# A change to a kernel

A Trainium2 kernel in raw Bass. Each change is traced through the code before it is run; then its result is given, and at the end why.

## The inputs

From the reference program:

~~~python
D_MODEL = 1024
BATCH = 1
SEQ = 512
DEPTH = 1
DEC_BATCH = 8
DEC_SEQ = 8
PAST_LEN = 1024
PAGE_SIZE = 128
SSM_WIDTH = D_MODEL // 2
SSM_GROUP = 16
SSM_GROUPS = SSM_WIDTH // SSM_GROUP
SSM_STATE = 64
N_HEADS = 8
N_KV_HEADS = 2
Q_PER_KV = N_HEADS // N_KV_HEADS
HEAD_DIM = 64
ATTN_WIDTH = N_HEADS * HEAD_DIM
KV_WIDTH = N_KV_HEADS * HEAD_DIM
WINDOW = 128
ROPE_DIM = HEAD_DIM // 4
ROPE_THETA = 500000.0
SPLITS = [SSM_WIDTH, SSM_WIDTH + ATTN_WIDTH, SSM_WIDTH + ATTN_WIDTH + KV_WIDTH,
          SSM_WIDTH + ATTN_WIDTH + 2 * KV_WIDTH, SSM_WIDTH + ATTN_WIDTH + 2 * KV_WIDTH + D_MODEL]
IN_WIDTH = SSM_WIDTH + ATTN_WIDTH + 2 * KV_WIDTH + 2 * D_MODEL
PEER_HEADS = 8
PEER_KEYS = 128
PEER_EXPERTS = PEER_KEYS * PEER_KEYS
PEER_KEY_DIM = 128
PEER_HALF = PEER_KEY_DIM // 2
PEER_TOPK = 16
PEER_BLOCK = 128
ALPHA = (2.0 * DEPTH) ** 0.25
BETA = (8.0 * DEPTH) ** -0.25
LN_EPS = 1e-5
NEG_INF = -1e30
kernel_name = "hybrid_s5_swa_peer_deepnorm_step"
~~~

The reference program's inputs, by name, type and shape:

~~~text
x_prompt: float32 [1, 512, 1024]
x_sample: float32 [8, 8, 1024]
cache_k_win: float32 [1, 8, 128, 2, 64]
cache_v_win: float32 [1, 8, 128, 2, 64]
state_ssm_re: float32 [1, 8, 32, 64]
state_ssm_im: float32 [1, 8, 32, 64]
w_in: float32 [1, 1024, 3328]
b_in: float32 [1, 3328]
ssm_a_re: float32 [1, 32, 64]
ssm_a_im: float32 [1, 32, 64]
ssm_log_dt: float32 [1, 32]
ssm_b_re: float32 [1, 32, 64, 16]
ssm_b_im: float32 [1, 32, 64, 16]
ssm_c_re: float32 [1, 32, 16, 64]
ssm_c_im: float32 [1, 32, 16, 64]
ssm_d: float32 [1, 512]
w_glu: float32 [1, 512, 2048]
b_glu: float32 [1, 2048]
attn_sinks: float32 [1, 8]
w_attn_up: float32 [1, 512, 1024]
w_out: float32 [1, 1024, 1024]
ln1_g: float32 [1, 1024]
ln1_b: float32 [1, 1024]
peer_wq: float32 [1, 1024, 1024]
peer_k1: float32 [1, 8, 128, 64]
peer_k2: float32 [1, 8, 128, 64]
peer_u: float32 [1, 16384, 1024]
peer_v: float32 [1, 16384, 1024]
ln2_g: float32 [1, 1024]
ln2_b: float32 [1, 1024]
~~~

## The kernel

This version passes the check below. Parts that the changes do not touch are left out, as marked.

~~~python
import math
from contextlib import ExitStack
# ... lines 3 to 9 stand in the diff
SSM, G, GC, NS = 512, 32, 16, 64
# ... lines 11 to 16 stand in the diff
KT = DM // 128
ALPHA, EPS, NEG = 2.0 ** 0.25, 1e-5, -1e30
TILES = [(0, 64)] + [(64 + 128 * j, 128) for j in range(4)]
GROUPS = [[1, 0], [2, 3, 4]]
COLS = [(0, 192), (192, 384)]
FIRST = 24
REC_SPLIT = 18
ORDER = [1, 0, 2, 3, 4]
PIECES = 8
LATER_PIECES = 6
EARLY = 72
U_PLACES = ([0, 1, 2, 3, 4, 5, 10], [0, 1, 2, 3, 10, 11], [0, 1, 2, 3] + list(range(6, 12)))
V_PLACES = ([0, 1, 2, 3, 4, 5, 6, 7, 8], [0, 1, 2, 3, 4, 5], [0, 1, 2, 3, 4, 5] + list(range(9, 22)))
V_LAG = {1: 4, 0: 4, 2: 8, 3: 8, 4: 8}
GATE_LAG = 4
# ... lines 32 to 38 stand in the diff
SLOT, LANDING, IN_FLIGHT = 2.6, 4.0, 4
VECTOR_BEHIND = {"qkv": 2, "s": 1, "p": 1, "pv": 1, "merge": 2, "drain_wo": 1, "ln": 1}
DIAGS, LATE_DIAGS = 8, 16
STEP_SLOTS = 4
HALF_STEP = 2
CHOICES = {1: [(0, 2), (2, 4), (4, 8)], 2: [(0, 2), (2, 4), (4, 8)]}
AHEAD = 2
AHEAD_PLACES = 7
_SMALL = [("bu", 4), ("ident", 128), ("fold", 64), ("are", GP), ("aim", GP), ("ldt", GP), ("bb", 2 * GP * GC),
          ("cc", 2 * GP * GC), ("k12", NH * KEYS), ("maskp", 2 * WIN),
          ("h0", 2 * GP * NSEQ), ("dskip", G * GC), ("masks", 2 * (WIN + 64)), ("rope", 5 * ROPE), ("bgs", 8), ("bga", 8), ("bglu", 16),
          ("sinkp", NH), ("sinks", NKV), ("iota", TOPK), ("bqkv", 768)]
SM, _c = {}, 0
for _n, _w in _SMALL:
    SM[_n] = (_c, _c + _w)
    _c += _w
SMC = _c
def n_slots(t):
    return 64 if t == 0 else 128
def choices(t):
    return CHOICES.get(t, [(0, 4), (4, 8)])
def part_of(t, h):
    return next(p for p, (h0, h1) in enumerate(choices(t)) if h0 <= h < h1)
def chosen(t, p):
    return sum(len(choices(o)) for o in ORDER[:ORDER.index(t)]) + p + 1
def schedule():
    gates = lambda m: [("gs", 0, m), ("ga", 0, m)]
    s = [("tables",), ("u",), ("ut",), ("uc",), ("qkv", 0), ("ca", 0), ("qkv", 1), ("ca", 1), ("wt",),
         ("turn", 0), ("turn", 1), ("ws",), ("rec",), ("k", 0), ("k", 1),
         ("ss",)] + gates(0) + gates(1) + gates(2) + gates(3)
    s += [("pvs",), ("s", 0, 0), ("p", 0, 0)] + gates(4) + gates(5) + [("pt", 0, 0), ("pv", 0, 0), ("s", 0, 1), ("p", 0, 1)] + gates(6) + gates(7)
    s += [("pt", 0, 1), ("pv", 0, 1)] + [("ups", 0, m) for m in range(8)] + [("y", 0), ("y", 1), ("ht",)]
    s += [("merge", 0, m) for m in range(8)]
    wo = lambda t, hf: [("wo_last", t, hf), ("drain_wo", t, hf)]
    s += wo(1, 0) + wo(1, 1) + [("ln", 1), ("wo_last", 0, 0), ("xt", 1)] + [("wqf", h) for h in range(AHEAD)] + [("sc", 1, 0), ("wo_last", 0, 1)]
    s += [("top", 1, 0), ("top", 1, 1), ("choose", 1, 0), ("index", 1, 0), ("drain_wo", 0, 0), ("drain_wo", 0, 1), ("ln", 0), ("xt", 0)] + [("wql", h) for h in range(AHEAD)]
    s += [("wq", 0, 2), ("wq", 0, 3), ("sc", 1, 1)] + [("wq", 0, h) for h in range(4, 8)]
    first = [[("top", 1, 2)], [("top", 1, 3)], [("choose", 1, 1), ("sc", 1, 2)], [("index", 1, 1)]]
    first += [[("top", 1, h)] for h in range(4, 8)] + [[("choose", 1, 2)], [("index", 1, 2), ("sc", 0, 0)]]
    parts = [(j, kv) for j in range(1, 4) for kv in range(2)]
    attention = [[("qkv", 2)], [("qkv", 3)], [("qkv", 4)], [("turn", 2), ("turn", 3), ("turn", 4)], [("s", *parts[0])], [("p", *parts[0]), ("s", *parts[1])]]
    for n in range(1, len(parts)):
        attention.append([("pt", *parts[n - 1]), ("p", *parts[n])])
        attention.append([("pv", *parts[n - 1])] + ([("s", *parts[n + 1])] if n + 1 < len(parts) else []))
    attention += [[("pt", *parts[-1])], [("pv", *parts[-1])]]
    mix = [first[0], attention[0], first[1], first[2], attention[1], first[3]]
    first, attention = first[4:], attention[2:]
    for n, entry in enumerate(attention):
        mix.append(entry)
        if n < len(first):
            mix.append(first[n])
# ... lines 90 to 95 left out
    mix += [[("sc", 2, 0), ("sc", 2, 1)], [("wait",)]] + [[("top", 2, h)] for h in range(2)] + [[("choose", 2, 0)], [("index", 2, 0)]]
    tops = [[("top", 0, h)] for h in range(4)] + [[("choose", 0, 0), ("sc", 0, 1)], [("index", 0, 0)]]
    tops += [[("top", 0, h)] for h in range(4, 8)] + [[("choose", 0, 1)], [("index", 0, 1), ("fold",)]]
    cost = lambda entry: sum(sum(COST[i[0]]) for i in entry)
# ... lines 100 to 118 left out
    late = [[("top", 2, 2)], [("top", 2, 3), ("sc", 2, 2)], [("choose", 2, 1)], [("index", 2, 1)]]
    late += [[("top", 2, h)] for h in range(4, 8)] + [[("choose", 2, 2)], [("index", 2, 2)]]
    for t in ORDER[2:]:
        s.append(("banks", t))
        nxt = [("sc", t + 1, 0), ("sc", t + 1, 1)] + [("top", t + 1, h) for h in range(4)] + [("choose", t + 1, 0), ("index", t + 1, 0)]
        nxt += [("top", t + 1, h) for h in range(4, 8)] + [("choose", t + 1, 1), ("index", t + 1, 1)]
# ... lines 125 to 147 left out
def half_steps_behind(items, lag):
    out, held, begun, between = [], [], False, False
    for item in items:
        begun = begun or item[0] == "peer"
        if begun and item[0] in lag:
# ... lines 153 to 170 left out
def rows_on_vector(items):
    steps = [(t, c) for t in ORDER[:2] for c in range(n_slots(t) // HALF_STEP)]
    load = []
    for engine, order in enumerate((half_steps_behind(items, VECTOR_BEHIND), mixer_first(items))):
        sums, n = [0.0] * (len(steps) + 1), -1 + engine
        for item in order:
# ... lines 177 to 180 left out
            elif n >= engine:
                sums[min(n, len(steps))] += COST.get(item[0], (0, 0))[engine]
        load.append(sums)
    out, vector, tensor, came, done = set(), 0.0, 0.0, 0.0, []
    for n, (t, c) in enumerate(steps):
# ... lines 186 to 190 left out
        for k in range(max(0, ready), ready + HALF_STEP + (STEP_SLOTS if last else 0)):
            if k and vector + V_BY_VECTOR < tensor + V_BY_TENSOR:
                out.add((t, k))
# ... lines 194 to 200 left out
def item_jobs(item):
# ... lines 202 to 225 left out
    if k == "pt":
        return [(("pt", *a, i), "A", []) for i in range(2)]
# ... lines 228 to 247 left out
    if k == "sc":
        return [(("sc", a[0], side, a[1]), "S", []) for side in range(2)]
# ... lines 250 to 252 left out
class Plan:
    def __init__(self):
        self.items = schedule()
        self.on_vector = rows_on_vector(self.items)
        self.filled, self.drained, self.before, self.bank = {}, {}, {}, {}
        self.passed, self.index, self.pieces, self.last_use = {}, {}, [], {}
        scores = self.items.index(("sc", ORDER[0], 0))
        scores_read = 0
        last, n, counts, turn, kinds = {}, 0, {"D": 0, "A": 0, "S": 0, "P": 0}, 0, {}
        for at, item in enumerate(self.items):
            kinds[item[0]] = kinds.get(item[0], 0) + 1
            self.index[item] = kinds[item[0]]
            for key, who, pieces in item_jobs(item):
                if key[0] == "po":
                    bank = 6 + key[2]
                elif key[0] == "sc":
# ... lines 269 to 283 left out
            if item[0] == "top" and item[2] + 1 == choices(item[1])[part_of(*item[1:])][1]:
                scores_read += 2
            self.passed[item] = (n, counts["D"], counts["A"], scores_read)
def hybrid_step(nc, io):
# ... lines 288 to 298 left out
    with ctx:
# ... lines 300 to 315 left out
        def s(name, *dims):
            a, b = SM[name]
            v = small[:, a:b]
            if len(dims) == 2:
                v = v.rearrange("p (a b) -> p a b", a=dims[0])
            if len(dims) == 3:
                v = v.rearrange("p (a b c) -> p a b c", a=dims[0], b=dims[1])
            return v
        def view(at, *dims):
            v = R[:, at:at + math.prod(dims)]
            if len(dims) == 2:
                v = v.rearrange("p (a b) -> p a b", a=dims[0])
            if len(dims) == 3:
                v = v.rearrange("p (a b c) -> p a b c", a=dims[0], b=dims[1])
            if len(dims) == 4:
                v = v.rearrange("p (a b c d) -> p a b c d", a=dims[0], b=dims[1], c=dims[2])
            return v
# ... lines 333 to 349 left out
        qTg = [early[:, 1024:1536].rearrange("p (h n) -> p h n", h=4), view(26240, 4, 384)]
        oTg = [view(4352, 4, 192), view(26240, 4, 384)]
        kT, rt = view(31008, TOK), view(31584, 4, 10, 8)
        Pg, Psm = [view(2304, 4, 2 * WIN), view(27776, 4, 2 * WIN), wring[:, 7, :].rearrange("p (a b) -> p a b", a=4)], view(2304, 4, WIN + 64)
        def P_of(j, kv):
            return Pg[(2 if kv else 1) if j else 0]
        PTg = [view(3328, 2, 4, 128), view(28800, 2, 4, 128)]
        kc, vc = view(23296, NSEQ, WIN), view(23296 + 1024, NSEQ, WIN)
        sg = view(11008, 2, 8, 192)
        gateg = [view(2304, 2, 1, 192), view(23936, 2, 3, 384)]
        partg = [view(2688, 2, 192), view(30848, 2, 384)]
        mTg = [view(23296, KT, 192), view(27776, KT, 384)]
        q2P0, q2B = view(23296, NH, WIN), view(23936, NH, 384)
        def q2T(t, h):
            if t > 1:
                return q2B[:, h, rel(t):rel(t) + TILES[t][1]]
            if t == 1 and h < AHEAD:
                return view(2304 + 128 * h, 128)
            if t == 1 and h > 4:
                return view(25472 + 128 * (h - 5), 128)
            return q2P0[:, h, :] if t else hgT[:, h // 2, 64 * (h % 2):64 * (h % 2) + 64]
        ln1, ln2 = view(11008, 2, DM), view(18176, 2, DM)
        x1 = [view(a, DM) for a in (0, 1024, 15104, 16128, 17152)]
        early_rows = [view(15104 + 1024 * i, DM) for i in range(5)]
        ring_u = [view(5888 + 1024 * i, DM) for i in range(4)] + early_rows[0:2] + [wring[:, i, :] for i in (0, 1, 2, 3, 6, 7)]
        ring_v = [view(a, DM) for a in (9984, 20224, 21248, 22272)] + [disc[:, 0:DM], small[:, SM["h0"][0]:SM["h0"][0] + DM]] + \
                 early_rows[2:5] + [wring[:, 4 + i, :] for i in range(2)] + [view(27008 + 1024 * i, DM) for i in range(4)] + \
                 [xT[:, :, :].rearrange("p a b -> p (a b)")[:, DM * i:DM * i + DM] for i in range(4)] + \
                 [hgT[:, :, :].rearrange("p a b -> p (a b)")[:, DM * i:DM * i + DM] for i in range(2)] + [view(11008, DM)]
        late_place = [view(23936 + 1024 * i, 1024) for i in range(2)]
        def weights(p):
            return wring[:, slot_of[p], :] if slot_of[p] < PIECES else late_place[slot_of[p] - PIECES - AHEAD] if p[0] else \
# ... lines 382 to 394 stand in the diff
        pos = view(4800, NH, TOPK).bitcast(U32)
        pos2 = view(4928, 2, NH * TOPK).bitcast(U32)
        idx, idxf = view(5184, 2, 128).bitcast(U32), view(5440, 64).bitcast(U32)
        first_banks = ctx.enter_context(nc.psum_tensor("first_banks", [128, 1024], F32))
        bank = [first_banks[:, 512 * i:512 * i + 512] for i in range(2)]
        bank += [ctx.enter_context(nc.psum_tensor(f"bank{i}", [128, 512], F32)) for i in range(2, 8)]
        filled = sem("bank_filled")
        drained = {"D": sem("bank_drained_by_vector"), "A": sem("bank_drained_by_scalar"), "S": sem("scores_read_by_vector"),
                   "P": sem("row_sums_read_by_vector")}
        w_here = [sem(f"weights_in_slot{i}") for i in range(PIECES + AHEAD + 2)]
        small_in, xT_in, caches_in, x_in, ln_in = (sem(n) for n in ("small_in", "xT_in", "caches_in", "x_in", "ln_in"))
        tables_in = sem("ssm_parameters_in")
        xT2_in, x2_in, ln2_in = sem("xT2_in"), sem("x2_in"), sem("ln2_in")
        vstep, astep, pstep = sem("vector_step"), sem("scalar_step"), sem("gpsimd_step")
        tables_ready = sem("ssm_tables_ready")
        toep_zero = sem("toeplitz_zeroed")
        kernel_ready = sem("impulse_response_ready")
        toep_in = sem("toeplitz_placed")
        states_ready, later_states = sem("chunk_states_ready"), sem("later_chunk_states_ready")
        roped = sem("rotary_done")
        scored = sem("scores_masked")
        expd_s = sem("exponentials_ready")
        inverse_s = sem("inverse_sums_ready")
        probs = sem("probabilities_ready")
        sig = sem("gates_ready")
        merged = sem("merged_part_ready")
        var_s, std_s = sem("variance_ready"), sem("deviation_ready")
        x1_s = sem("x1_tile_ready")
        x1_banks = sem("x1_tile_in_first_banks")
        sc_s, sce_s = sem("top_scores_ready"), sem("top_exponentials_ready")
        idx_s = sem("expert_indices_ready")
        fold_in = sem("folded_sample_in")
# ... lines 427 to 433 left out
        def wait_item(eng, item):
            f, d, a, sc = plan.passed[item]
# ... lines 436 to 438 left out
            if sc:
                eng.wait_ge(drained["S"], sc)
# ... lines 441 to 451 left out
        class Ring:
            def __init__(self, places):
                self.place, self.nth, self.before, holds = [], [], [], {}
                for q in range(len(on_dve)):
                    part, first = (0, 0) if q < EARLY else (1, EARLY) if q < slot_base[2] else (2, slot_base[2])
                    p = places[part][(q - first) % len(places[part])]
# ... lines 458 to 463 left out
        for q in range(len(on_dve)):
            if not on_dve[q]:
                first = slot_base[2] - sum(on_dve[:slot_base[2]])
                d = len(diag_at)
                at = d % DIAGS if d < first else (d - first) % LATE_DIAGS
# ... lines 469 to 474 left out
        def _(sp):
            xv = io["xT"].rearrange("(k p) n -> p k n", p=128)
            sp.dma_start(xT[:, :, 0:192], xv[:, :, 0:192]).then_inc(xT_in, 16)
            for i, p in enumerate(pieces):
# ... lines 479 to 486 left out
                if p == (1, "gs", 5):
                    wait_item(sp, ("sc", 0, 1))
# ... lines 489 to 499 left out
        def _(pool):
# ... lines 501 to 515 left out
            for c in range(FIRST, CH):
# ... lines 517 to 519 left out
                nc.gpsimd.tensor_tensor(p1, p1, Wst[:, :, :, c], ALU.add).then_inc(pstep, 1)
                pool.wait_ge(pstep, steps + 3)
                last = nc.gpsimd.tensor_tensor(H[:, :, :, c + 1], p1, p2, ALU.add)
# ... lines 523 to 530 left out
            nc.gpsimd.tensor_tensor(st1, H[:, :, :, 0:NSEQ], a8[:, 0].unsqueeze(3).broadcast_to([128, 2, GP, NSEQ]), ALU.mult).then_inc(pstep, 1)
            nc.gpsimd.tensor_tensor(st2, H[:, 1::-1, :, 0:NSEQ], a8[:, 1].unsqueeze(3).broadcast_to([128, 2, GP, NSEQ]),
                                    ALU.mult).then_inc(pstep, 1)
            pool.wait_ge(pstep, steps + 3)
            nc.gpsimd.tensor_tensor(st1, st1, st2, ALU.add).then_inc(pstep, 1)
            pool.wait_ge(pstep, steps + 4)
            nc.gpsimd.tensor_tensor(fin[:, :, :, 1:1 + NSEQ], st1, Wst[:, :, :, 0:NSEQ], ALU.add).then_inc(later_states, 1)
# ... lines 538 to 545 left out
            def place(q):
                t = next(t for t in ORDER[::-1] if slot_base[t] <= q)
                return t, q - slot_base[t], idxf if t == 0 else idx[:, ORDER.index(t) % 2, :]
            def u_row(q):
# ... lines 550 to 554 left out
                for p, (h0, h1) in enumerate(choices(t)):
                    if t and k == TOPK * h0:
# ... lines 557 to 561 left out
                elif u_at.place[q] == 11:
                    pool.wait_ge(filled, plan.filled[("pt", 3, 1, 1)])
                pool.indirect_dma_start(ring_u[u_at.place[q]], None, io["pu"],
                                        bass.IndirectOffsetOnAxis(ind[:, k:k + 1], 0)).then_inc(g_u[u_at.place[q]], 16)
            def v_row(q):
# ... lines 567 to 571 left out
                elif v_at.place[q] in (19, 20):
                    pool.wait_ge(filled, plan.filled[("sc", 0, 1, 1)])
# ... lines 574 to 577 left out
            for t in ORDER:
                first, end = slot_base[t], slot_base[t] + n_slots(t)
                for q in range(first, end):
                    u_row(q)
                    if q - V_LAG[t] >= first:
# ... lines 583 to 586 left out
        def _(pe):
# ... lines 588 to 742 left out
            def do_pt(j, kv):
                P = P_of(j, kv)
                pe.wait_ge(probs, 1 + plan.index[("s", j, kv)])
                for i in range(2):
                    b = enter(("pt", j, kv, i))
# ... lines 748 to 750 left out
            def do_pv(j, kv):
                PT = PTg[group(j + 1)]
                b = enter(("o", j, kv))
                after(("pt", j, kv, 1))
# ... lines 755 to 832 left out
            def do_sc(t, i):
# ... lines 834 to 837 left out
                k12 = s("k12", NH, KEYS)
                sides = [(enter(("sc", t, side, i)), slice(64 * side, 64 * side + 64)) for side in range(2)]
# ... lines 840 to 866 left out
                    pe.wait_ge(v_used_d, by_dve[slot_base[t] + n_slots(t) - 1])
                    for hf in range(2):
                        last = mm(bank[6 + hf][0:TILES[t][1], :], s("fold") if t == 0 else ident, acc[:, 512 * hf:512 * hf + 512],
                                  start=False, stop=True)
                    last.then_inc(v_used, 1)
            here = {"u": do_u, "ut": do_ut, "uc": do_uc, "wt": do_wt, "k": do_k, "ws": do_ws, "y": do_y, "ht": do_ht, "qkv": do_qkv,
                    "turn": do_turn, "ss": do_ss, "pvs": do_pvs, "s": do_s, "pt": do_pt, "pv": do_pv, "gs": do_gs, "ga": do_ga, "ups": do_ups, "merge": do_merge,
                    "wo": do_wo, "wo_last": do_wo_last, "xt": do_xt, "wq": do_wq, "wqf": do_wqf, "wql": do_wql, "sc": do_sc, "peer": do_peer, "last": do_last}
            for item in mixer_first(plan.items):
                if item[0] in here:
                    here[item[0]](*item[1:])
        @block.vector
        def _(dve):
            V = nc.vector
            steps = [0]
            def step(ins):
                steps[0] += 1
                ins.then_inc(vstep, 1)
                dve.wait_ge(vstep, steps[0])
            def drain(key, ins):
                who, n = plan.drained[key]
                ins.then_inc(drained[who], 1)
                dve.wait_ge(drained[who], n)
            def full(key):
                dve.wait_ge(filled, plan.filled[key])
                return bank[plan.bank[key]]
            def cmul(out, x, y, t1, t2):
                n = x.shape[2]
                step(V.tensor_tensor(t1, x, y[:, 0:1, :].broadcast_to([128, 2, n]), ALU.mult))
                step(V.tensor_tensor(t2, x[:, 1::-1, :], y[:, 1:2, :].broadcast_to([128, 2, n]), ALU.mult))
                step(V.tensor_tensor(out[:, 0, :], t1[:, 0, :], t2[:, 0, :], ALU.subtract))
                step(V.tensor_tensor(out[:, 1, :], t1[:, 1, :], t2[:, 1, :], ALU.add))
# ... lines 899 to 904 stand in the diff
                step(V.tensor_copy(a_[:, 0, :], s("are")))
                step(V.tensor_copy(a_[:, 1, :], s("aim")))
                step(V.scalar_tensor_tensor(out=w, in0=a_, scalar=1.0 / 256, in1=cx[:, 7, 0:1, :].broadcast_to([128, 2, GP]),
                                            op0=ALU.mult, op1=ALU.mult))
                step(V.tensor_scalar(T, w, 1.0 / 8, None, ALU.mult))
                step(V.tensor_scalar(T[:, 0, :], T[:, 0, :], 1.0, None, ALU.add))
                for k in range(7, 0, -1):
                    step(V.tensor_scalar(wk, w, 1.0 / k, None, ALU.mult))
                    cmul(T, wk, T, ta, tb)
                    if k > 1:
                        step(V.tensor_scalar(T[:, 0, :], T[:, 0, :], 1.0, None, ALU.add))
                step(V.tensor_copy(E, T))
                for _ in range(8):
                    step(V.tensor_copy(wk, E))
                    step(V.tensor_scalar(wk[:, 0, :], wk[:, 0, :], 2.0, None, ALU.add))
                    cmul(E, wk, E, ta, tb)
                step(V.tensor_tensor(ta, a_, a_, ALU.mult))
                step(V.tensor_tensor(tb[:, 0, :], ta[:, 0, :], ta[:, 1, :], ALU.add))
                step(V.reciprocal(tb[:, 1, :], tb[:, 0, :]))
                step(V.tensor_tensor(wk, a_, tb[:, 1:2, :].broadcast_to([128, 2, GP]), ALU.mult))
                step(V.tensor_scalar(wk[:, 1, :], wk[:, 1, :], -1.0, None, ALU.mult))
                cmul(num, E, wk, ta, tb)
                small1 = T1.rearrange("p a b c -> p (a b c)")[:, 0:256].rearrange("p (g c) -> p g c", c=GC)
                small2 = T2.rearrange("p a b c -> p (a b c)")[:, 0:256].rearrange("p (g c) -> p g c", c=GC)
                def over_c(x):
                    return x.unsqueeze(2).broadcast_to([128, GP, GC])
                step(V.tensor_tensor(small1, bb[:, 0], over_c(num[:, 0, :]), ALU.mult))
                step(V.tensor_tensor(small2, bb[:, 1], over_c(num[:, 1, :]), ALU.mult))
                step(V.tensor_tensor(Bb[:, 0], small1, small2, ALU.subtract))
                step(V.tensor_tensor(small1, bb[:, 0], over_c(num[:, 1, :]), ALU.mult))
                step(V.tensor_tensor(small2, bb[:, 1], over_c(num[:, 0, :]), ALU.mult))
                step(V.tensor_tensor(Bb[:, 1], small1, small2, ALU.add))
                step(V.memset(pw[:, 0, :, 0], 1.0))
                step(V.memset(pw[:, 1, :, 0], 0.0))
                step(V.tensor_scalar(pw[:, 0, :, 1], E[:, 0, :], 1.0, None, ALU.add))
# ... lines 940 to 942 left out
                step(V.tensor_copy(a8[:, 0], pw[:, 0:1, :, 8].broadcast_to([128, 2, GP])))
                step(V.tensor_scalar(a8[:, 1, 0, :], pw[:, 1, :, 8], -1.0, None, ALU.mult))
                step(V.tensor_copy(a8[:, 1, 1, :], pw[:, 1, :, 8]))
            def outer(out0, out1, x, powers, hf, n, sign):
                g = slice(8 * hf, 8 * hf + 8)
                t1, t2 = T1[:, :, 0:n, :], T2[:, :, 0:n, :]
                X = [x[:, r, g, :].unsqueeze(2).broadcast_to([128, 8, n, GC]) for r in range(2)]
                Q = [powers[r][:, g, :].unsqueeze(3).broadcast_to([128, 8, n, GC]) for r in range(2)]
                step(V.tensor_tensor(t1, X[0], Q[0], ALU.mult))
                step(V.tensor_tensor(t2, X[1], Q[1], ALU.mult))
                step(V.tensor_tensor(out0[:, g], t1, t2, ALU.subtract))
                step(V.tensor_tensor(t1, X[0], Q[1], ALU.mult))
                step(V.tensor_tensor(t2, X[1], Q[0], ALU.mult))
                if sign > 0:
                    return V.tensor_tensor(out1[:, g], t1, t2, ALU.add)
                return V.scalar_tensor_tensor(out=out1[:, g], in0=t1, scalar=-1.0, in1=t2, op0=ALU.mult, op1=ALU.subtract)
# ... lines 959 to 969 left out
            def do_k(hf):
# ... lines 971 to 973 left out
                step(V.tensor_tensor(eye_d[0:GC], s("dskip", G, GC)[0:GC], ident[0:GC, 0:GC].unsqueeze(1).broadcast_to([GC, G, GC]), ALU.mult))
                V.tensor_tensor(Kt[0:GC, :, 0, :], Kt[0:GC, :, 0, :], eye_d[0:GC], ALU.add).then_inc(kernel_ready, 1)
# ... lines 976 to 978 left out
            def recur(c0, c1):
                for c in range(c0, c1):
                    step(V.tensor_tensor(ta, H[:, :, :, c], a8[:, 0], ALU.mult))
                    step(V.tensor_tensor(tb, H[:, 1::-1, :, c], a8[:, 1], ALU.mult))
                    step(V.tensor_tensor(ta, ta, Wst[:, :, :, c], ALU.add))
                    ins = V.tensor_tensor(H[:, :, :, c + 1], ta, tb, ALU.add)
# ... lines 985 to 989 left out
            def do_qkv(t):
# ... lines 991 to 994 left out
                drain(("q", t), V.tensor_tensor(z[0:tn, 0:512], b[0:tn, :], s("bqkv")[0:tn, 0:512], ALU.add))
                b = full(("kv", t))
                drain(("kv", t), V.tensor_tensor(z[0:tn, 512:768], b[0:tn, 0:256], s("bqkv")[0:tn, 512:768], ALU.add))
                hd = z[0:tn, 0:640].rearrange("p (h d) -> p h d", d=HD)
                lo, hi = hd[:, :, 0:8], hd[:, :, 8:16]
                cos, sin = (rope[0:tn, t, r, :].unsqueeze(1).broadcast_to([tn, 10, 8]) for r in range(2))
# ... lines 1001 to 1004 left out
                step(V.tensor_tensor(lo, rt[0:tn, 0], rt[0:tn, 1], ALU.subtract))
                V.tensor_tensor(hi, rt[0:tn, 2], rt[0:tn, 3], ALU.add).then_inc(roped, 1)
                dve.wait_ge(roped, plan.index[("qkv", t)])
            def softmax_begin(scores, sink, width, st):
                mx, ex = (stat[:, 8 * i:8 * i + width] for i in range(2))
                step(V.tensor_reduce(mx, scores, AX, ALU.max))
                step(V.tensor_tensor(mx, mx, sink, ALU.max))
                step(V.tensor_tensor(ex, sink, mx, ALU.subtract))
                V.tensor_scalar(mx, mx, -1.0, None, ALU.mult).then_inc(scored, 1)
            def softmax_end(n, scores, width, st):
                ex, sm, rs = (stat[:, 8 * i:8 * i + width] for i in range(1, 4))
                dve.wait_ge(expd_s, n)
                step(V.tensor_reduce(sm, scores, AX, ALU.add))
                step(V.tensor_tensor(sm, sm, ex, ALU.add))
# ... lines 1019 to 1021 left out
            def do_ss():
                for kv in range(2):
                    for hf in range(2):
                        b = full(("ss", kv, hf))
                        drain(("ss", kv, hf), V.scalar_tensor_tensor(out=Psm[:, 2 * kv + hf, :], in0=b[:, 0:WIN + 64], scalar=HD ** -0.5,
                                                                     in1=masks[:, hf, :], op0=ALU.mult, op1=ALU.add))
                sk = stat[:, 60:64]
                step(V.tensor_copy(sk.rearrange("p (a b) -> p a b", a=2), s("sinks").unsqueeze(2).broadcast_to([128, 2, 2])))
# ... lines 1030 to 1039 left out
            def do_s(j, kv):
                P = P_of(j, kv)
                for hf in range(2):
                    b = full(("s", j, kv, hf))
                    if hf == 0:
                        dve.wait_ge(filled, plan.filled[("pt", j - 1, kv, 1) if j > 1 else ("pt", 0, 0, 1) if kv and not j else ("spn",)])
                    o = P[:, 2 * hf:2 * hf + 2, :]
                    if j == 0:
                        step(V.memset(o[:, :, 0:128], NEG))
                        drain(("s", j, kv, hf), V.scalar_tensor_tensor(
                            out=o[:, :, 128:256], in0=b[:, :].rearrange("p (a n) -> p a n", a=2)[:, :, 128:256], scalar=HD ** -0.5,
                            in1=maskp[:, 128:256].unsqueeze(1).broadcast_to([128, 2, 128]), op0=ALU.mult, op1=ALU.add))
                    else:
                        drain(("s", j, kv, hf), V.scalar_tensor_tensor(
                            out=o, in0=b[:, :].rearrange("p (a n) -> p a n", a=2), scalar=HD ** -0.5,
                            in1=maskp.unsqueeze(1).broadcast_to([128, 2, 256]), op0=ALU.mult, op1=ALU.add))
# ... lines 1056 to 1067 left out
            def do_merge(g, m):
# ... lines 1069 to 1076 left out
                half = V.scalar_tensor_tensor(out=q[:, 0], in0=b[:, 0:cn], scalar=s("bglu")[:, m:m + 1], in1=gt[:, 2 if g else 0],
                                              op0=ALU.add, op1=ALU.mult)
                if g == 0:
                    step(half)
                    step(V.tensor_tensor(q[:, 0], q[:, 0], s_gate, ALU.mult))
                    drain(("gl", g, m), V.tensor_tensor(mTg[g][:, m, :], q[:, 0], a_gate, ALU.add))
                    return
                drain(("gl", g, m), half)
                step(V.tensor_tensor(q[:, 0], q[:, 0], s_gate, ALU.mult))
                b = full(("up", g, m))
                step(V.tensor_tensor(q[:, 1], b[:, 0:cn], a_gate, ALU.mult))
                drain(("up", g, m), V.tensor_tensor(mTg[g][:, m, :], q[:, 0], q[:, 1], ALU.add))
            norms = [0]
            def layer_norm(out, r, tn, ln, halves=None):
                norms[0] += 1
                st, mv = stat[0:tn, 64:76], stat[0:tn, 76:78]
                for hf in range(2):
                    step(V.bn_stats(st[:, 6 * hf:6 * hf + 6], r[:, 512 * hf:512 * hf + 512]))
                step(V.bn_aggr(mv, st))
                V.tensor_scalar(stat[0:tn, 78:79], mv[:, 1:2], EPS, None, ALU.add).then_inc(var_s, 1)
                dve.wait_ge(std_s, norms[0])
                step(V.reciprocal(stat[0:tn, 78:79], stat[0:tn, 79:80]))
                for hf in range(2) if halves else ():
                    a = slice(512 * hf, 512 * hf + 512)
                    step(V.scalar_tensor_tensor(out=r[:, a], in0=r[:, a], scalar=mv[:, 0:1], in1=ln[0:tn, 0, a], op0=ALU.subtract, op1=ALU.mult))
                    V.scalar_tensor_tensor(out=out[:, a], in0=r[:, a], scalar=stat[0:tn, 78:79], in1=ln[0:tn, 1, a],
                                           op0=ALU.mult, op1=ALU.add).then_inc(halves, 1)
                if halves:
                    return
                step(V.scalar_tensor_tensor(out=r, in0=r, scalar=mv[:, 0:1], in1=ln[0:tn, 0, :], op0=ALU.subtract, op1=ALU.mult))
                return V.scalar_tensor_tensor(out=out, in0=r, scalar=stat[0:tn, 78:79], in1=ln[0:tn, 1, :], op0=ALU.mult, op1=ALU.add)
            def wo_half(t, hf):
                tn, half = TILES[t][1], slice(512 * hf, 512 * hf + 512)
                b = full(("wo", t, hf))
# ... lines 1111 to 1116 stand in the diff
                dve.wait_ge(ln_in, 16)
                tn = TILES[t][1]
                layer_norm(x1[t][0:tn, :], x1[t][0:tn, :], tn, ln1).then_inc(x1_s, 1)
                dve.wait_ge(x1_s, plan.index[("ln", t)])
            def top_keys(t, h):
                tn = TILES[t][1]
                def begun(ins):
                    steps[0] += 1
                    ins.then_inc(vstep, 1)
                    return steps[0]
                def done_with(n):
                    dve.wait_ge(vstep, n)
                sides, part = range(2), part_of(t, h)
                h0, h1 = choices(t)[part]
                sc = [full(("sc", t, side, part))[0:tn, 128 * (h - h0):128 * (h - h0) + 128] for side in sides]
                va, vb = ([v16[0:tn, side, h, c:c + 8] for side in sides] for c in (0, 8))
                ia, ib = ([i16[0:tn, side, h, c:c + 8] for side in sides] for c in (0, 8))
                left = [scr[0:tn, 128 * side:128 * side + 128] for side in sides]
                best = [begun(V.max(out=va[side], in_=sc[side])) for side in sides]
                for side in sides:
                    done_with(best[side])
                    begun(V.max_index(out=ia[side], in_max=va[side], in_values=sc[side]))
                out = []
                for side in sides:
                    ins = V.match_replace(out=left[side], in_to_replace=va[side], in_values=sc[side], imm_value=-3.0e38)
                    if h == h1 - 1:
                        ins.then_inc(drained["S"], 1)
                    else:
                        out.append(begun(ins))
                next_best = []
                for side in sides:
                    if h == h1 - 1:
                        dve.wait_ge(drained["S"], plan.drained[("sc", t, side, part)][1])
                    else:
                        done_with(out[side])
                    next_best.append(begun(V.max(out=vb[side], in_=left[side])))
# ... lines 1153 to 1164 stand in the diff
                done_with(replaced)
                step(V.max(out=top[0:tn, h, 8:16], in_=rest))
                step(V.max_index(out=pos[0:tn, h, 8:16], in_max=top[0:tn, h, 8:16], in_values=rest))
            def lookup(t, part, side):
# ... lines 1169 to 1181 stand in the diff
                nh, heads, half = h1 - h0, slice(h0, h1), slice(TOPK * h0, TOPK * h1)
# ... lines 1183 to 1202 stand in the diff
                step(V.reciprocal(rs, sm))
                V.tensor_tensor(gt, gt, rs.unsqueeze(2).broadcast_to([tn, nh, TOPK]), ALU.mult).then_inc(idx_s, 1)
                dve.wait_ge(idx_s, chosen(t, part))
            def do_top(t, h):
                top_keys(t, h)
            def groups_to(t, c):
                return slot_base[t] // STEP_SLOTS + c + 1
            def gated(t, c):
                n = ORDER.index(t)
                gt = gtf if t == 0 else gts[:, n % 2, :]
                dve.wait_ge(act_s, groups_to(t, c))
                k = slice(STEP_SLOTS * c, STEP_SLOTS * c + STEP_SLOTS)
                V.tensor_tensor(aact[:, n % 2, k], hact[:, n % 2, k], gt[:, k], ALU.mult).then_inc(a_s, 1)
            def add_row(t, k):
                n, q = ORDER.index(t), slot_base[t] + k
                if not on_dve[q]:
                    return
                dve.wait_ge(a_s, groups_to(t, k // STEP_SLOTS))
                dve.wait_ge(g_v[v_at.place[q]], 16 * v_at.nth[q])
                if t > 1 and not any(on_dve[slot_base[t]:q]):
                    step(V.tensor_scalar(acc, x1[t], ALPHA, None, ALU.mult))
                if t < 2 and not any(on_dve[slot_base[t]:q]):
                    if n:
                        dve.wait_ge(v_used, by_pe[slot_base[t] - 1] + 1)
                    V.tensor_scalar(acc, ring_v[v_at.place[q]], aact[:, n % 2, k:k + 1], None, ALU.mult).then_inc(v_used_d, 1)
                else:
                    if by_dve[q] > 1:
                        dve.wait_ge(v_used_d, by_dve[q] - 1)
                    V.scalar_tensor_tensor(out=acc, in0=ring_v[v_at.place[q]], scalar=aact[:, n % 2, k:k + 1], in1=acc,
                                           op0=ALU.mult, op1=ALU.add).then_inc(v_used_d, 1)
            def do_peer(t, c):
# ... lines 1234 to 1238 left out
                for k in range(HALF_STEP * c, HALF_STEP * c + HALF_STEP):
                    q = base + k
                    dve.wait_ge(g_u[u_at.place[q]], 16 * u_at.nth[q])
                    V.tensor_tensor_reduce(out=ring_u[u_at.place[q]], in0=ring_u[u_at.place[q]], in1=first_banks[:, :] if t > 1 else x1[t], scale=1.0, scalar=0.0,
                                           op0=ALU.mult, op1=ALU.add, accum_out=hdot[:, n % 2, k:k + 1]).then_inc(dots, 1)
# ... lines 1244 to 1254 left out
            def do_final(t):
# ... lines 1256 to 1258 left out
                for hf in range(2):
                    half = slice(512 * hf, 512 * hf + 512)
                    if t == ORDER[-1]:
                        dve.wait_ge(v_used_d, by_dve[-1])
                        drain(("po", t, hf), V.tensor_tensor(x1[t][0:tn, half], acc[:, half], bank[6 + hf][0:tn, :], ALU.add))
                        continue
                    drain(("po", t, hf), V.scalar_tensor_tensor(out=x1[t][0:tn, half], in0=x1[t][0:tn, half], scalar=ALPHA,
                                                                in1=bank[6 + hf][0:tn, :], op0=ALU.mult, op1=ALU.add))
# ... lines 1267 to 1270 left out
            here = {"tables": do_tables, "ca": do_ca, "k": do_k, "rec": do_rec, "qkv": do_qkv, "ss": do_ss, "pvs": do_pvs,
                    "s": do_s, "p": do_p, "pv": do_pv, "ups": do_ups, "merge": do_merge, "drain_wo": do_drain_wo, "ln": do_ln, "top": do_top, "choose": do_choose,
# ... lines 1273 to 1278 left out
        def _(act):
            S = nc.scalar
            steps = [0]
            def step(ins):
                steps[0] += 1
                ins.then_inc(astep, 1)
                act.wait_ge(astep, steps[0])
# ... lines 1286 to 1390 left out
            def do_pt(j, kv):
                n, PT = plan.items.index(("pt", j, kv)), PTg[group(j + 1)]
                act.wait_ge(filled, max(plan.filled[k] for k in (("so",), *[("o", *i[1:]) for i in plan.items[:n] if i[0] == "pv"])))
                for i in range(2):
                    b = full(("pt", j, kv, i))
                    drain(("pt", j, kv, i), copy(PT[:, i].rearrange("p a b -> p (a b)"), b[:, :]))
# ... lines 1397 to 1445 left out
            def do_choose(t, part):
                n, tn = ORDER.index(t), TILES[t][1]
                h0, h1 = choices(t)[part]
                half = slice(TOPK * h0, TOPK * h1)
                act.wait_ge(sc_s, chosen(t, part))
                S.activation(gts[0:tn, n % 2, half], gts[0:tn, n % 2, half], ACT.Exp).then_inc(sce_s, 1)
            def do_banks(t):
                f, d, a, sc = plan.passed[("banks", t)]
# ... lines 1454 to 1456 left out
                for hf in range(2):
                    half = slice(512 * hf, 512 * hf + 512)
                    copy(bank[hf], x1[t][:, half]).then_inc(x1_banks, 1)
            def do_fold():
                n = ORDER.index(0)
                act.wait_ge(idx_s, chosen(0, 1))
                act.dma_start(idxf[0:64, :], idx[0:64, n % 2, 0:64]).then_inc(fold_in, 16)
                act.dma_start(idxf[64:128, :], idx[0:64, n % 2, 64:128]).then_inc(fold_in, 16)
# ... lines 1465 to 1506 left out
            here = {"tables": do_tables, "u": do_u, "ut": do_ut, "uc": do_uc, "wt": do_wt, "k": do_k, "ws": do_ws, "y": do_y, "ht": do_ht,
                    "turn": do_turn, "ss": do_ss, "pvs": do_pvs, "s": do_s, "p": do_p, "pt": do_pt, "gs": do_gs, "ga": do_ga, "merge": do_merge,
                    "ln": do_ln, "xt": do_xt, "wq": do_wq, "wqf": do_wqf, "wql": do_wql, "choose": do_choose, "fold": do_fold, "banks": do_banks, "peer": do_peer, "last": do_last,
                    "final": do_final}
            for item in half_steps_behind(plan.items, {"turn": 1, "s": 1, "p": 1, "pt": 1, "gs": 1, "ga": 1, "merge": 1, "ln": 1, "xt": 1, "wq": 1}):
# ... lines 1512 to 1519 left out
def packed_inputs(I):
# ... lines 1521 to 1526 left out
    wq = wq.reshape(DM, NH, HD)[:, order].reshape(DM, 512)
    bq = bq.reshape(NH, HD)[order].reshape(512)
    kmaj = lambda w: w.reshape(-1, 128, w.shape[1]).transpose(1, 0, 2)
    wu, wq, wkv, wgs, wga = (kmaj(w) for w in (wu, wq, wkv, wgs, wga))
    glu, up = kmaj(f("w_glu")), kmaj(f("w_attn_up").reshape(NH, HD, DM)[order].reshape(512, DM))
# ... lines 1532 to 1539 left out
    def pairs(a):
        a = a.reshape(GP, 2, NS, *a.shape[2:])
        return np.moveaxis(a, 0, 2).reshape(128, GP, *a.shape[3:])
    freqs = np.float32(500000.0) ** (-np.arange(0, ROPE, 2, dtype=np.float32) / np.float32(ROPE))
    pos = np.concatenate([np.tile(PAST + np.arange(STEP), NSEQ), np.arange(SEQ)]).astype(np.float32)
    ang = (pos[:, None] * freqs[None, :]).astype(np.float32)
    tab = np.stack([np.cos(ang.astype(np.float64)), np.sin(ang.astype(np.float64))], 1).astype(np.float32)
    rope = np.zeros((128, 5, 2, 8), np.float32)
    for t, (t0, tn) in enumerate(TILES):
        rope[:tn, t] = tab[t0:t0 + tn]
    q, k = np.arange(128)[:, None], np.arange(256)[None, :]
    maskp = np.where((128 + q - k >= 0) & (128 + q - k < WIN), 0.0, NEG).astype(np.float32)
    masks = np.full((128, 2, WIN + 64), NEG, np.float32)
    row = np.arange(128)
    for hf in range(2):
# ... lines 1555 to 1558 left out
    rep = lambda v: np.broadcast_to(v, (128, v.size))
    per = lambda v: v.reshape(-1, 128).T
# ... lines 1561 to 1563 left out
    dsk = np.zeros((128, G * GC), np.float32)
    parts = {
        "ident": np.eye(128, dtype=np.float32), "fold": np.tile(np.eye(64, dtype=np.float32), (2, 1)),
        "are": pairs(f("ssm_a_re")), "aim": pairs(f("ssm_a_im")),
        "ldt": pairs(np.broadcast_to(f("ssm_log_dt")[:, None], (G, NS))),
        "bb": np.stack([pairs(f("ssm_b_re")), pairs(f("ssm_b_im"))], 1),
        "cc": np.stack([pairs(f("ssm_c_re").transpose(0, 2, 1)), pairs(f("ssm_c_im").transpose(0, 2, 1))], 1),
        "k12": np.concatenate([f("peer_k1").transpose(2, 0, 1), f("peer_k2").transpose(2, 0, 1)]),
        "maskp": maskp, "masks": masks, "rope": rope, "h0": np.stack([pairs(re), pairs(im)], 1),
        "bu": per(bu), "bgs": per(bgs), "bga": per(bga), "bglu": per(f("b_glu")),
        "sinkp": rep(sinks), "sinks": sink_rows, "dskip": rep(f("ssm_d")), "iota": rep(np.arange(TOPK, dtype=np.float32)),
# ... lines 1575 to 1602 left out
~~~

## The check

Each version is built for the chip and then run in the instruction-level simulator with its race detector on. The run must end, and the outputs must be finite and agree with the reference within bounds. A version can fail by a data race, a semaphore race, a deadlock, NaN or inf, wrong values, a read of memory that it has not written, or a refusal by the build. The simulator fills memory that was never written with NaN and refuses most reads of bytes that still belong to an earlier tile.

## Change 1, to the kernel above

~~~diff
--- before.py
+++ after.py
@@ -3,7 +3,7 @@
 import numpy as np
 import concourse.bass as bass
 from concourse import mybir
-F32, U32 = mybir.dt.float32, mybir.dt.uint32
+F32, U32, I32 = mybir.dt.float32, mybir.dt.uint32, mybir.dt.int32
 ALU, ACT = mybir.AluOpType, mybir.ActivationFunctionType
 AX = mybir.AxisListType.X
 DM, SEQ, NSEQ, STEP, PAST = 1024, 512, 8, 8, 1024
@@ -11,6 +11,8 @@
 NH, NKV, HD, WIN, ROPE = 8, 2, 64, 128, 16
 HP = NH // NKV
 NE, KEYS, TOPK, HALF = 16384, 128, 16, 64
+WIDE, NARROW = 4, 3
+PAIRS = WIDE * TOPK + (TOPK - WIDE) * NARROW
 TOK = NSEQ * STEP + SEQ
 CH = TOK // STEP
 GP = G // 2
@@ -32,7 +34,7 @@
 LAST_BY_VECTOR = 8
 SPREAD = 184
 CHOSEN_FROM, CHOSEN_TO = 50, 112
-COST = {"top": (5.0, 0), "choose": (4.6, 0), "index": (5.0, 0), "sc": (0, 2.5), "s": (4.1, 1.0), "p": (2.8, 0), "pt": (0, 1.4),
+COST = {"top": (4.3, 0), "choose": (3.9, 0), "index": (3.9, 0), "sc": (0, 2.5), "s": (4.1, 1.0), "p": (2.8, 0), "pt": (0, 1.4),
         "pv": (0.4, 1.6), "qkv": (2.4, 10.3), "turn": (0, 1.2), "gs": (0, 5.5), "ga": (0, 5.5), "merge": (2.2, 8.2), "wo": (0, 3.5), "wo_last": (0, 7.0), "drain_wo": (0.7, 0),
         "ln": (6.2, 0), "xt": (0, 1.3), "wq": (0.3, 5.5), "fold": (0, 0), "wait": (4.0, 0), "final": (7.0, 0)}
 DOT, V_BY_VECTOR, V_BY_TENSOR = 1.31, 1.29, 1.95
@@ -382,13 +384,14 @@
                 ring_v[AHEAD_PLACES + slot_of[p] - PIECES]
         diagonal = [small[:, SM["bb"][0] + 128 * i:SM["bb"][0] + 128 * i + 128] for i in range(DIAGS)] + \
                    [view(12032 + 128 * i, 128) for i in range(LATE_DIAGS - DIAGS)]
-        cand = view(13056, TOPK, TOPK)
-        eq = view(13056, NH * TOPK // 2, TOPK)
+        cand = view(13056, PAIRS)
+        eq = view(13056, NH * TOPK // 2, TOPK).bitcast(I32)
         acc = view(14080, DM)
         scr = view(2048, 256)
         v16, i16f = view(2304, 2, NH, TOPK), view(2560, 2, NH, TOPK)
         top = view(2816, NH, TOPK)
-        posf, ef = view(2944, 2, NH * TOPK), view(3200, 2, NH * TOPK)
+        posf, ef = view(2944, 2, NH * TOPK), view(3200, NH * TOPK)
+        starts = view(3328, 2, 1, TOPK)
         gts, gtf = view(3456, 2, 128), view(3712, 64)
         hdot, hact, aact = view(3776, 2, 128), view(4032, 2, 128), view(4288, 2, 128)
         i16 = view(4544, 2, NH, TOPK).bitcast(U32)
@@ -899,6 +902,12 @@
             ta, tb, w, wk, T, E = (cx[:, i, :, :] for i in range(6))
             a_, num = cx[:, 6, :, :], cx[:, 8, :, :]
             bb, cc = s("bb", 2, GP * GC).rearrange("p a (g c) -> p a g c", c=GC), s("cc", 2, GP * GC).rearrange("p a (g c) -> p a g c", c=GC)
+            def pair_starts():
+                first, second = starts[:, 0, 0, :], starts[:, 1, 0, :]
+                step(V.tensor_scalar(second, s("iota"), float(NARROW), float(WIDE * (TOPK - NARROW)), ALU.mult, ALU.add))
+                step(V.scalar_tensor_tensor(out=first, in0=s("iota"), scalar=float(TOPK), in1=second, op0=ALU.mult, op1=ALU.min))
+                step(V.tensor_scalar(first, first, float(KEYS), None, ALU.mult))
+                step(V.tensor_scalar(second, s("iota"), float(KEYS), None, ALU.mult))
             def small_tables():
                 dve.wait_ge(tables_in, 16)
                 dve.wait_ge(astep, 1)
@@ -1111,6 +1120,8 @@
                 drain(("wo", t, hf), V.scalar_tensor_tensor(out=x1[t][0:tn, half], in0=x1[t][0:tn, half], scalar=ALPHA,
                                                             in1=b[0:tn, :], op0=ALU.mult, op1=ALU.add))
             def do_drain_wo(t, hf):
+                if (t, hf) == (1, 0):
+                    pair_starts()
                 dve.wait_ge(x2_in if t > 1 else x_in, 16 * len(GROUPS[group(t)]))
                 wo_half(t, hf)
             def do_ln(t):
@@ -1153,12 +1164,14 @@
                 done_with(next_best[0])
                 begun(V.max_index(out=ib[0], in_max=vb[0], in_values=left[0]))
                 done_with(next_best[1])
-                cd = cand[0:tn].rearrange("p a b -> p (a b)")
-                sums = begun(V.tensor_tensor(cand[0:tn], v16[0:tn, 0, h, :].unsqueeze(2).broadcast_to([tn, TOPK, TOPK]),
-                                             v16[0:tn, 1, h, :].unsqueeze(1).broadcast_to([tn, TOPK, TOPK]), ALU.add))
+                cd = cand[0:tn]
+                for i0, i1, nj in ((0, WIDE, TOPK), (WIDE, TOPK, NARROW)):
+                    pairs = cd[:, 0:WIDE * TOPK] if i0 == 0 else cd[:, WIDE * TOPK:PAIRS]
+                    sums = begun(V.tensor_tensor(pairs.rearrange("p (a b) -> p a b", b=nj), v16[0:tn, 0, h, i0:i1].unsqueeze(2).broadcast_to([tn, i1 - i0, nj]),
+                                                 v16[0:tn, 1, h, 0:nj].unsqueeze(1).broadcast_to([tn, i1 - i0, nj]), ALU.add))
                 begun(V.max_index(out=ib[1], in_max=vb[1], in_values=left[1]))
                 done_with(sums)
-                rest = scr[0:tn, 0:256]
+                rest = scr[0:tn, 0:PAIRS]
                 done_with(begun(V.max(out=top[0:tn, h, 0:8], in_=cd)))
                 replaced = begun(V.match_replace(out=rest, in_to_replace=top[0:tn, h, 0:8], in_values=cd, imm_value=-3.0e38))
                 begun(V.max_index(out=pos[0:tn, h, 0:8], in_max=top[0:tn, h, 0:8], in_values=cd))
@@ -1169,13 +1182,11 @@
                 tn = TILES[t][1]
                 h0, h1 = choices(t)[part]
                 nh, nk, heads, half = h1 - h0, TOPK * (h1 - h0), slice(h0, h1), slice(TOPK * h0, TOPK * h1)
-                same = eq[0:tn, 0:nk]
-                of_heads = same.rearrange("p (h k) a -> p h k a", h=nh)
-                step(V.tensor_tensor(same, posf[0:tn, side, half].unsqueeze(2).broadcast_to([tn, nk, TOPK]),
-                                     s("iota")[0:tn].unsqueeze(1).broadcast_to([tn, nk, TOPK]), ALU.is_equal))
-                step(V.tensor_tensor(of_heads, of_heads, i16f[0:tn, side, heads].unsqueeze(2).broadcast_to(
-                                     [tn, nh, TOPK, TOPK]), ALU.mult))
-                step(V.tensor_reduce(ef[0:tn, side, half], same, AX, ALU.add))
+                past = eq[0:tn, 0:nk]
+                step(V.tensor_tensor(past.rearrange("p (h k) a -> p h k a", h=nh),
+                                     posf[0:tn, side, half].rearrange("p (h k) -> p h k", h=nh).unsqueeze(3).broadcast_to([tn, nh, TOPK, TOPK]),
+                                     i16f[0:tn, side, heads].unsqueeze(2).broadcast_to([tn, nh, TOPK, TOPK]), ALU.add))
+                step(V.tensor_reduce(ef[0:tn, half] if side else pos2[0:tn, 0, half], past.bitcast(U32), AX, ALU.min))
             def do_choose(t, part):
                 n, tn = ORDER.index(t), TILES[t][1]
                 h0, h1 = choices(t)[part]
@@ -1183,20 +1194,22 @@
                 gt = gts[0:tn, n % 2, half].rearrange("p (h k) -> p h k", h=nh)
                 p64 = pos[0:tn, heads].rearrange("p h k -> p (h k)")
                 V.tensor_tensor(gt, top[0:tn, heads], top[0:tn, heads, 0:1].broadcast_to([tn, nh, TOPK]), ALU.subtract).then_inc(sc_s, 1)
-                step(V.tensor_scalar(pos2[0:tn, 0, half], p64, 4, None, ALU.logical_shift_right))
-                step(V.tensor_scalar(pos2[0:tn, 1, half], p64, 15, None, ALU.bitwise_and))
+                step(V.tensor_scalar(posf[0:tn, 0, half], p64, float(KEYS), None, ALU.mult))
+                step(V.scalar_tensor_tensor(out=i16f[0:tn, :, heads], in0=i16[0:tn, :, heads], scalar=1.0,
+                                            in1=starts[0:tn].broadcast_to([tn, 2, nh, TOPK]), op0=ALU.mult, op1=ALU.subtract))
+                lookup(t, part, 0)
+                step(V.tensor_scalar(pos2[0:tn, 1, half], pos2[0:tn, 0, half], KEYS * (TOPK - 1), None, ALU.bitwise_and))
+                step(V.tensor_scalar(pos2[0:tn, 0, half], pos2[0:tn, 0, half], KEYS - 1, None, ALU.bitwise_and))
                 step(V.tensor_copy(posf[0:tn, :, half], pos2[0:tn, :, half]))
-                step(V.tensor_copy(i16f[0:tn, :, heads], i16[0:tn, :, heads]))
-                lookup(t, part, 0)
             def do_index(t, part):
                 n, tn = ORDER.index(t), TILES[t][1]
                 h0, h1 = choices(t)[part]
                 nh, half = h1 - h0, slice(TOPK * h0, TOPK * h1)
                 gt = gts[0:tn, n % 2, half].rearrange("p (h k) -> p h k", h=nh)
                 lookup(t, part, 1)
-                step(V.scalar_tensor_tensor(out=ef[0:tn, 0, half], in0=ef[0:tn, 0, half], scalar=float(KEYS), in1=ef[0:tn, 1, half],
+                step(V.scalar_tensor_tensor(out=ef[0:tn, half], in0=posf[0:tn, 0, half], scalar=float(KEYS), in1=ef[0:tn, half],
                                             op0=ALU.mult, op1=ALU.add))
-                step(V.tensor_copy(idx[0:tn, n % 2, half], ef[0:tn, 0, half]))
+                step(V.tensor_copy(idx[0:tn, n % 2, half], ef[0:tn, half]))
                 dve.wait_ge(sce_s, chosen(t, part))
                 sm, rs = stat[0:tn, 32:32 + nh], stat[0:tn, 40:40 + nh]
                 step(V.tensor_reduce(sm, gt, AX, ALU.add))
~~~

### Trace

1. The hunks in order.
   - Adds the `I32` name.
   - Adds `WIDE, NARROW = 4, 3` and `PAIRS = 64 + 12*3 = 100`.
   - Lowers the `COST` of top, choose and index, which feeds the schedule and `rows_on_vector`.
   - Views in R: `cand` is 100 wide at 13056, `eq` is I32, `ef` shrinks to 3200..3328, and `starts` takes 3328..3360.
   - Adds `pair_starts`, four vector steps.
   - Calls it in `do_drain_wo(1, 0)`.
   - `top_keys` builds sums in two instructions, and `rest` is 100 wide.
   - `lookup` becomes an add and a min reduction.
   - `do_choose` and `do_index` use the new encoding. No PSUM bank or new semaphore is touched.

2. Do 100 pairs always hold the best 16? Both key lists are sorted, so pair (i, j) has (i+1)(j+1)-1 pairs at least as good. It can be needed only when the product is at most 16. For i = 0..3 all 16 columns are kept. For i = 4, j+1 <= 3; for i = 15, j = 0. Three columns cover rows 4..15, so the set suffices. Equal values only allow an equally good choice.

3. Where do rows begin? `second` is first 3i + 52 and `first` is min(16i, 3i + 52).
   - i = 0 gives 0 and i = 3 gives min(48, 61) = 48.
   - i = 4 gives 64 from both forms.
   - i = 5 gives 67 and i = 15 gives 97.
   
   The layout puts 64 values in `cd[:, 0:64]` and 36 in `cd[:, 64:100]` with b = 3, so row i begins at 64 + 3(i-4) = 3i + 52. The starts agree. Both rows are then multiplied by 128, with `second` restarted from iota. Each instruction goes through `step`, so the dependent reads are ordered by vstep.

4. Side 0 by hand. `posf[0]` is 128p, and `i16f[0]` is key_i - 128*start_i. Their sum is 128(p - start_i) + key_i, with key_i in 0..127.
   - p = 0: row 0 gives key_0; row 1 gives -2048 + key_1, negative.
   - p = 50: row 3 gives 256 + key_3, row 2 gives 2304 + key_2, row 4 is negative.
   - p = 99: row 15 gives 256 + key_15, row 14 gives 640 + key_14.
   
   A negative I32 word read as U32 is near 4.29e9. The Trainium skill's Vector page says the engine computes in fp32 and integers are exact below 2^24. The large words may round but stay far above the candidates, whose largest magnitude is under 12800. The min is therefore the wanted row, exact.

5. Decoding. `pos2[1] = m & 1920` keeps 128j for j = 0..15, and `pos2[0] = m & 127` keeps key_i. The read of `pos2[0]` for the first mask finishes under `step` before the in-place second mask. Both are copied to `posf`. Side 1 sums 128j + key_k - 128k; k = j gives key_j, k = j-1 gives at least 128, and k = j+1 is negative. The min is key_j. `do_index` then forms posf[0]*128 + ef, below 16384. The expert index is right.

6. Does `starts` sit on live data? `PTg[0] = view(3328, 2, 4, 128)` covers it. The schedule places `("pv", 0, 1)` before all `("merge", 0, m)`, and `drain_wo(1, 0)` after them. The Vector engine's merges drain gl banks that the tensor engine fills after those pv matmuls; the Trainium skill's TensorE page says matmuls complete in program order. So the last reads of `PTg[0]` and the copies behind them are past. Group 1 uses 28800, so it does not return. `Pg[0]` and `Psm` end at 3328 and 3072; `q2T` for heads 0 and 1 ends at 2560; `gts` begins at 3456. No printed view overwrites 3328..3360 later. The former `ef` also used those columns, but only from the first index on, which is later; the interval since `drain_wo(1, 0)` is what step 6 covers. Lines 333 to 349 are left out and may hold another view.

7. Who writes iota? It arrives in `small`. The diagonals overwrite 1024 columns from bb (bb and cc), and `ring_v` overwrites 1024 from h0: 256 + 512 + 256 of masks. Iota lies beyond both. Its load wait is in left-out lines, but bqkv, directly behind iota, is read by `do_qkv` much earlier.

8. `top_keys` ordering. Two sums instructions are begun; `sums` holds the count of the second. `done_with(sums)` comes after a later `max_index`, all on one engine; the Trainium skill says the Vector queue is strict FIFO, so the count includes both sums. `v16` for side 1 is ready through `done_with(next_best[1])`, side 0 through the lower count. Could `rest`, `scr[0:100]`, be written while `left[0]` is still read? The wait on the max over `cd` has a later count than both `ib` searches. That closes it. The final step also covers `pos[0:8]` before the next head rewrites `cand`.

9. Sharing of 13056. `eq` spans 1024 words to 14080, exactly where `acc` begins; `cand` ends at 13156. Lookup steps all complete before another `top_keys` runs on the engine, and vice versa. `LATE_DIAGS` views end at 13056. Heads of other parts written between choose and index touch other slices of `i16`, `v16` and `pos`; `i16f` is written only in choose, for its own heads.

10. Operand legality. All new operands are in SBUF, 4-byte, and start in partition 0. `i16` U32 times 1.0 minus F32 into F32 is a conversion on read. For that instruction `in1` is [2, nh, 16] with a zero step in the middle, three free dims that do not merge. Other printed `scalar_tensor_tensor` operands of rank four in `outer` may merge to two. The Trainium skill does not give a pattern limit for this instruction, so no refusal follows. The min reduction into U32 is not an accumulation, and a lossless integer at these sizes.

11. `COST` changes only reassign rows and item placing. `by_dve`, `by_pe`, ring counts and bank counts are computed from the same plan, so waits move together. Their selection lines are partly left out.

12. Weighing: the arithmetic, coverage and liveness close. The riskiest new access is the early write of `starts` over `PTg[0]`, closed by `full` on the gl banks before `drain_wo(1, 0)`. Remaining doubt lies in the rank of the new `scalar_tensor_tensor` operand and in unseen views. The forecast is a pass.

Verdict before the run: it passes the check (chance of passing: 73 in 100).

### Result

The version was refused by the build.

~~~text
AssertionError: scalar_tensor_tensor: in1 lowers to [[31944, 128], [16, 2], [0, 2], [1, 16]], which has 3 free dimensions of more than one element; the compiler back end takes at most two besides the partition dimension (contiguous dimensions merge: slice or rearrange the operand so that they do, or issue one scalar_tensor_tensor per outer index) (the compiler back end: "ScalarTensorTensor instruction requires 2D or 3D inputs")
  line 1609, in kernel: hybrid_step(nc, io)
  line 881, in hybrid_step: @block.vector
  line 1290, in _: here[item[0]](*item[1:])
  line 1198, in do_choose: step(V.scalar_tensor_tensor(out=i16f[0:tn, :, heads], in0=i16[0:tn, :, heads], scalar=1.0,
~~~

## Trying a fix

The message refuses `in1` of the `scalar_tensor_tensor` in `do_choose`, which the change added. `starts[0:tn].broadcast_to([tn, 2, nh, TOPK])` has, beside the 128 partitions at pitch 31944, two sides at step 16, `nh` = 2 heads at step 0 and 16 columns at step 1. The zero step merges with neither neighbour, so three dimensions remain where two are allowed. Step 10 saw this shape but wrongly ruled out a refusal. The repair can drop one dimension while keeping both subtractions before `lookup`. One instruction per side does so: `in1` becomes heads at step 0 and columns at step 1, while a side's heads and columns in `i16` and `i16f` merge. The new `scalar_tensor_tensor` operands in `pair_starts` and `do_index` have one free dimension and can stay.

~~~diff
--- before.py
+++ after.py
@@ -1196,6 +1196,7 @@
                 V.tensor_tensor(gt, top[0:tn, heads], top[0:tn, heads, 0:1].broadcast_to([tn, nh, TOPK]), ALU.subtract).then_inc(sc_s, 1)
                 step(V.tensor_scalar(posf[0:tn, 0, half], p64, float(KEYS), None, ALU.mult))
-                step(V.scalar_tensor_tensor(out=i16f[0:tn, :, heads], in0=i16[0:tn, :, heads], scalar=1.0,
-                                            in1=starts[0:tn].broadcast_to([tn, 2, nh, TOPK]), op0=ALU.mult, op1=ALU.subtract))
+                for side in range(2):
+                    step(V.scalar_tensor_tensor(out=i16f[0:tn, side, heads], in0=i16[0:tn, side, heads], scalar=1.0,
+                                                in1=starts[0:tn, side].broadcast_to([tn, nh, TOPK]), op0=ALU.mult, op1=ALU.subtract))
                 lookup(t, part, 0)
                 step(V.tensor_scalar(pos2[0:tn, 1, half], pos2[0:tn, 0, half], KEYS * (TOPK - 1), None, ALU.bitwise_and))
~~~

Each `in1` now has two free dimensions for two heads and for four, and the pair writes the same values as before. Both go through `step`, so `lookup` still reads finished data; the only new count is one more `vstep` increment, held by the local counter. No space is added. The refusal stopped the build before `lookup` was emitted, so a fault in its integer minimum or in an unprinted view over `starts` could still show. A pass is more likely. Chance of passing: 77 in 100.

The patched version passed the check.

The run confirms that one subtraction per side passes the build and the check; the patched version was not run on a chip. The patch cures the refusal and adds no order beyond one more `step`. It gives up only the single instruction over both sides and keeps the pair encoding. The integer minimum and the place of `starts` passed with it, though no run tested them alone. No further place to mend shows.

## Why change 1 failed

The rule comes from the build: `scalar_tensor_tensor` takes at most two free dimensions of more than one element after contiguous ones merge. A broadcast placed between the side dimension and the row of `starts` cannot be merged away.

Before the change, `V.tensor_copy(i16f[0:tn, :, heads], i16[0:tn, :, heads])` filled `i16f`; it is no `scalar_tensor_tensor`, so this rule was not in play.

On a chip. The build refuses this version, so no program exists and nothing reaches a chip.

The trace in hindsight. Step 10 reached the operand and described it correctly: "three free dims that do not merge". It then concluded that "no refusal follows" because it knew of no pattern limit. A missing limit was taken as permission, and the concern came back only as remaining doubt in step 12.

The comparison with `outer` did not help. Its inputs `T1[:, :, 0:n, :]` and `T2[:, :, 0:n, :]` likely merge in their last two dimensions, since both are taken up to `n` with the whole row behind; their allocation is left out. Step 10 itself said that they "may merge to two", so they are no example of three dimensions being accepted.

The arithmetic of steps 2 to 5 recounts correctly: 100 pairs, equal row starts, and a largest magnitude of 12799. The patched version keeps that encoding and passed the check.

To carry over. When a change adds a `scalar_tensor_tensor`, write out each operand's steps and counts, merge what is contiguous, and count the free dimensions of more than one element that are left against the limit of two. A broadcast between a side dimension and a contiguous row leaves three when each has more than one element, even where the other operands merge to two.
